# A change to a kernel

A Trainium2 kernel in raw Bass. Each change is traced through the code before it is run; then its result is given, and at the end why.

## The inputs

From the reference program:

~~~python
D_MODEL = 1024
BATCH = 1
SEQ = 256
DEPTH = 2
CTX_LEN = 256
GRID_W = 64
HEAD_DIM = 64
SSM_WIDTH = 512
SSM_GROUP = 16
SSM_GROUPS = SSM_WIDTH // SSM_GROUP
SSM_STATE = 64
DT_MIN = 0.001
DT_MAX = 0.1
GQA_HEADS = 8
GQA_KV_HEADS = 2
GQA_WIDTH = GQA_HEADS * HEAD_DIM
GQA_KV_WIDTH = GQA_KV_HEADS * HEAD_DIM
NA_HEADS = 8
NA_WIDTH = NA_HEADS * HEAD_DIM
NA_WIN_H = 8
NA_WIN_W = 16
Q_BLOCK = 128
ROPE_BASE = 10000.0
N_BRANCH = 3
IN_WIDTHS = (SSM_WIDTH, GQA_WIDTH, GQA_KV_WIDTH, GQA_KV_WIDTH, NA_WIDTH, NA_WIDTH, NA_WIDTH, N_BRANCH * D_MODEL)
IN_WIDTH = sum(IN_WIDTHS)
N_EXPERTS = 16
N_EXPERT_GROUPS = 4
EXPERTS_PER_GROUP = N_EXPERTS // N_EXPERT_GROUPS
TOP_K = 2
EXPERT_FF = 512
NORM_EPS = 1e-6
kernel_name = "hybrid_s5_gqa_natten_moe_dit"
~~~

The reference program's inputs, by name, type and shape:

~~~text
x: float32 [1, 256, 1024]
c: float32 [1, 1024]
ctx: float32 [1, 256, 1024]
c_ctx: float32 [1024]
w_mod: float32 [2, 1024, 6144]
b_mod: float32 [2, 6144]
norm1_g: float32 [2, 1024]
norm2_g: float32 [2, 1024]
w_in: float32 [2, 1024, 5888]
ssm_lam_re: float32 [2, 2, 32, 64]
ssm_lam_im: float32 [2, 2, 32, 64]
ssm_log_dt: float32 [2, 2, 32]
ssm_b_re: float32 [2, 2, 32, 64, 16]
ssm_b_im: float32 [2, 2, 32, 64, 16]
ssm_c_re: float32 [2, 2, 32, 16, 64]
ssm_c_im: float32 [2, 2, 32, 16, 64]
ssm_d: float32 [2, 512]
ssm_w_glu: float32 [2, 512, 512]
gqa_q_norm_g: float32 [2, 64]
gqa_k_norm_g: float32 [2, 64]
na_rpb: float32 [2, 8, 15, 31]
w_branch: float32 [2, 3, 512, 1024]
w_out: float32 [2, 1024, 1024]
router_w: float32 [1024, 16]
router_b: float32 [16]
moe_w_gate: float32 [2, 16, 1024, 512]
moe_w_up: float32 [2, 16, 1024, 512]
moe_w_down: float32 [2, 16, 512, 1024]
final_norm_g: float32 [1024]
~~~

## The kernel

This version passes the check below. Parts that the changes do not touch are left out, as marked.

~~~python
import math
from contextlib import ExitStack
import numpy as np
import concourse.bass as bass
from concourse import mybir
F32 = mybir.dt.float32
ALU = mybir.AluOpType
ACT = mybir.ActivationFunctionType
AX = mybir.AxisListType
P = 128
D = 1024
KD = D // P
CTX, LAT = 256, 256
NTOK = CTX + LAT
LAYERS = 2
GRID_W = 64
# ... lines 17 to 19 left out
WID = 512
KW = WID // P
WIN_W = 16
RPB_ROWS, RPB_COLS = 15, 31
RPB_PAD = 2 * GRID_W - 1
NGRP, GRP, NST = 32, 16, 64
STEP = P // GRP
NCH = NTOK // STEP
NCC = CTX // STEP
GQ = 4
NQ = NGRP // GQ
NPOS = 2 * STEP + 1
NEXP, EGRP = 16, 4
KF = 4
EPS = 1e-6
FAR = 1e30
ROUND = 12582912.0
SLOT = 2048
RING = 6
# ... lines 39 to 46 left out
S = []
for _parts in PARTS:
# ... lines 49 to 51 left out
        _at += _n
    _s["moe"] = _at
# ... lines 54 to 61 stand in the diff
        out[name] = slice(at, at + n)
        at += n
    return out, at
MISC, N_MISC = columns(("bmod", 48), ("n1", KD), ("n2", KD), ("qg", 1), ("kg", 1))
SSM, N_SSM = columns(("lre", NGRP), ("lim", NGRP), ("ldt", NGRP), ("bre", NGRP * GRP), ("bim", NGRP * GRP),
                     ("cre", NGRP * GRP), ("cim", NGRP * GRP))
# ... lines 68 to 79 stand in the diff
            for br in range(2) for i in range(KW) for half in range(2)
            for q0 in range(0 if layer == 0 else CTX, NTOK, P)]
LAG = 3
# ... lines 83 to 122 left out
class Link:
    def __init__(self, eng, sem):
        self.eng, self.sem, self.n = eng, sem, 0
    def __call__(self, ins, more=0):
        self.n += 1
        ins.then_inc(self.sem, 1)
        self.eng.wait_ge(self.sem, self.n + more)
def spread(ap, axis, n):
    v = ap.unsqueeze(axis)
    shape = list(v.shape)
    shape[axis] = n
    return v.broadcast_to(shape)
def backbone(nc, xT, wpack, misc, ssm, dskip, rpb, const, late, outT):
    ctx = ExitStack()
    with ctx:
        def sb(name, shape):
            return ctx.enter_context(nc.sbuf_tensor(name, shape, F32))
        def sem(name):
            return ctx.enter_context(nc.semaphore(name))
        def sems(name, n):
# ... lines 143 to 148 stand in the diff
        con = sb("con", [P, N_CON])
        mis = sb("mis", [P, LAYERS, N_MISC])
        qa = sb("qa", [P, KW, NTOK])
        ka = sb("ka", [P, NTOK])
        va = sb("va", [P, NTOK // P, P])
        qn = sb("qn", [P, KW, NTOK])
        kn = sb("kn", [P, KW, NTOK])
        vn = sb("vn", [P, NTOK // P, WID])
# ... lines 157 to 159 left out
        mrow = sb("mrow", [P, 512])
        rstd = sb("rstd", [P, NTOK])
        qsq = sb("qsq", [P, NTOK])
        qrs = rstd
# ... lines 164 to 170 stand in the diff
            n = int(np.prod(shape))
            assert start + n <= ARENA, (start, shape)
            v = arena[0:parts, start:start + n]
            if len(shape) > 1:
                names = "abcd"[:len(shape)]
                v = v.rearrange(f"p ({' '.join(names)}) -> p {' '.join(names)}", **dict(zip(names, shape)))
            return v, start + n
# ... lines 178 to 194 left out
        zs, _ = cut(SSM["bre"].start, [GQ, (NPOS - 2) * GRP], parts=GRP)
# ... lines 196 to 202 left out
        probs, a5 = cut(a4, [LAG + 1, NTOK])
        pt, a5 = cut(a5, [2, NTOK // P, P])
        yt, a5 = cut(a5, [KW, STEP * NCH])
        z, a5 = cut(a5, [KW, NTOK])
        mg, _ = cut(a3, [KD, NTOK])
# ... lines 208 to 229 stand in the diff
        tile_full, tile_free = sems("tile_full", BANKS), sems("tile_free", BANKS)
        turn_full, turn_free = sems("turn_full", 2), sems("turn_free", 2)
        out_full, out_free = sems("out_full", 2), sems("out_free", 2)
        dve_link, act_link, pool_link = sem("dve_link"), sem("act_link"), sem("pool_link")
        csil_zero, csil_done, mod_done = sem("csil_zero"), sem("csil_done"), sem("mod_done")
        sq_done, root_done, hx_done, h_done = sem("sq_done"), sem("root_done"), sem("hx_done"), sem("h_done")
        ssm_in = sem("ssm_in")
        u_out, ug_in, y_out, y_in = sem("u_out"), sem("ug_in"), sem("y_out"), sem("y_in")
        wm_done, scan_done = sem("wm_done"), sem("scan_done")
        trig_in, trig_out = sem("trig_in"), sem("trig_out")
        pow_done, cp_done, zd_done, tm_in = sem("pow_done"), sem("cp_done"), sem("zd_done"), sem("tm_in")
        qsq_done, qroot_done, qnorm_done, rope_done = (
            sem("qsq_done"), sem("qroot_done"), sem("qnorm_done"), sem("rope_done"))
        bias_in, bias_done = sem("bias_in"), sem("bias_done")
        max_done, inv_done, prob_done = sem("max_done"), sem("inv_done"), sem("prob_done")
# ... lines 245 to 260 stand in the diff
        def s_(name):
            return sm[:, SSM[name]]
        def bank(job):
            return tile_ps[:, JOB[job] % BANKS, :]
        def wait_full(eng, job, beyond=0):
            n = JOB[job]
            eng.wait_ge(tile_full[n % BANKS], n // BANKS + 1 + beyond)
        def wait_taken(eng, job, beyond=0):
            n = JOB[job]
            eng.wait_ge(tile_free[n % BANKS], n // BANKS + 1 + beyond)
        def wait_bank(pe, job, beyond=0):
# ... lines 272 to 276 left out
        def free(job, ins):
            ins.then_inc(tile_free[JOB[job] % BANKS], 1)
# ... lines 279 to 303 stand in the diff
            sp.dma_start(con[:], const_dram).then_inc(const_in, 16)
            sp.dma_start(mis[:], misc.rearrange("l p n -> p l n")).then_inc(const_in, 16)
            sp.dma_start(x[:], xT.rearrange("(k p) n -> p k n", p=P)).then_inc(const_in, 16)
            def load(dst, arrived, n):
                src = wpack[n] if isinstance(n, int) else wpack[bass.ds(n, 1)].rearrange("a p n -> (a p) n")
                sp.dma_start(dst, src).then_inc(arrived, 16)
# ... lines 310 to 316 stand in the diff
                    for n in range(RING):
                        sp.wait_ge(slot_used, (i - 1) * RING + (base + n + 1))
                        load(ring[:, n, :], slot_in[n], i * RING + (first + n))
                for n in range(n_static // RING * RING, n_static):
                    sp.wait_ge(slot_used, base + n - RING + 1)
                    load(ring[:, n % RING, :], slot_in[n % RING], first + n)
                for n in range(RING):
                    held = (n_static - 1 - n) // RING * RING + n
                    sp.wait_ge(slot_used, base + held + 1)
                    load(ring[:, n, :], slot_in[n], first + n_static + n)
                for o in range(2):
                    sp.wait_ge(out_free[o], (l + 1) * KW)
                sp.wait_ge(glu_done, (l + 1) * KW)
# ... lines 330 to 341 stand in the diff
            sp.wait_ge(stored, 16 * KD)
        @block.tensor
        def _(pe):
            def mm(out, lhsT, rhs, start=True, stop=True):
                return nc.tensor.matmul(out, lhsT, rhs, start=start, stop=stop)
            def slot(l, n, parts=KD):
                pe.wait_ge(slot_in[n % RING], 16 * (loads_before(l, n % RING) + n // RING + 1))
# ... lines 349 to 370 left out
            def modulation(l, n, first_slot, at, release=1):
                job = (l, "mr", n)
                wait_bank(pe, job)
                for half in range(2):
                    w = slot(at, first_slot + half, 4)
                    for k in range(4):
                        ins = mm(bank(job)[32 * k:32 * k + 32, :], csil[:, 4 * half + k, :], w[:, k, :],
                                 half == 0, half == 1)
                        if k == 0 and (release or half):
                            ins.then_inc(slot_used, 1 if half else release)
# ... lines 381 to 388 left out
            def projection(job, c0):
                l, kind, m = (*job, 0)[:3]
                at = S[l]
# ... lines 392 to 407 left out
            for l in range(LAYERS):
                c0 = 0 if l == 0 else CTX
                at = S[l]
# ... lines 411 to 489 left out
                for n in range(len(us) + LAG + 1):
                    if n < len(us):
                        br, i, half, q0, nk = us[n]
# ... lines 493 to 526 left out
                for hf in range(2):
                    for b in range(3):
                        n = at["mix"] + (hf * 3 + b) * 3
                        for m in range(KW):
                            w = slot(l, n + (0 if m < 2 else 2))
                            first = hf + b == 0
# ... lines 533 to 548 left out
                tiles = range(c0 // P, NTOK // P)
# ... lines 550 to 560 left out
                pe.wait_ge(chosen, l + 1)
# ... lines 562 to 564 left out
                for t in tiles:
                    product(job, [(c("model_mean"), pick[:, s]) for s in tiles if s < t] +
                            [(lat_[:, LATE["before"]], pick[:, t])],
                            bank(job)[:, t * NEXP:(t + 1) * NEXP], 0, t == tiles[0], False)
                product(job, [(c("model_mean"), pick[:, t]) for t in tiles], bank(job)[:, 64:64 + NEXP], 0, False)
# ... lines 570 to 633 stand in the diff
            A = nc.scalar.activation
            link = Link(act, act_link)
            def copy(job, out, src):
                wait_full(act, job)
                free(job, nc.scalar.copy(out, src))
            def squares(nn, c0, ready):
                for k in range(KD):
                    ready(k)
                    A(h[:, k, c0:], x[:, k, c0:], ACT.Square).then_inc(sq_done, 1)
            def root(nn, job, c0):
                wait_taken(act, job)
                A(rstd[:, c0:], rstd[:, c0:], ACT.Sqrt).then_inc(root_done, 1)
# ... lines 646 to 653 left out
            def copy_rows(l, n):
                at = mod_order.index((l, n))
                if at:
                    wait_full(act, (*mod_order[at - 1][:1], "mc", mod_order[at - 1][1]))
                copy((l, "mr", n), mrow[:], bank((l, "mr", n)))
            def copy_projection(job, c0):
                l, kind, m = (*job, 0)[:3]
# ... lines 661 to 673 left out
            def trigonometry(l):
                act.wait_ge(ssm_in, 32 * (l + 1))
                A(t8[:, 0], s_("ldt"), ACT.Exp).then_inc(trig_out, 1)
                act.wait_ge(trig_in, 2 * l + 1)
                A(t8[:, 1], t8[:, 1], ACT.Exp).then_inc(trig_out, 1)
                act.wait_ge(trig_in, 2 * l + 2)
                A(t8[:, 4], t8[:, 2], ACT.Sin).then_inc(trig_out, 1)
                A(t8[:, 5], t8[:, 2], ACT.Sin, scale=0.5).then_inc(trig_out, 1)
# ... lines 682 to 689 left out
            def head_squares(l, m, c0):
                t = c0 if m < KW else 0
                src = qa[:, m, t:] if m < KW else ka[:, t:]
                if m == 0:
                    for i in range(KW):
                        wait_taken(act, (l, "qa", i))
# ... lines 696 to 698 left out
                A(qsq[:, t:], src, ACT.Square).then_inc(qsq_done, 1)
            act.wait_ge(const_in, 48)
            act.wait_ge(csil_zero, 1)
            A(csil[:, :, 0:2], c("c").rearrange("p (k s) -> p k s", s=2), ACT.Silu).then_inc(csil_done, 1)
# ... lines 703 to 709 stand in the diff
                if l == 0:
# ... lines 711 to 737 left out
                for q in range(NQ + 1):
# ... lines 739 to 753 left out
                    if q <= KW:
                        t = c0 if q < KW else 0
                        wait_taken(act, (l, "qk_ms", q))
                        A(qrs[:, t:], qrs[:, t:], ACT.Sqrt).then_inc(qroot_done, 1)
# ... lines 758 to 767 left out
                for n in range(len(us) + LAG + 2):
# ... lines 769 to 785 left out
                    if B >= 0 and us[B][2:4] == (1, NTOK - P):
# ... lines 787 to 789 left out
                        nc.scalar.copy(bo[1 + br][:, i, c0:], out_ps[:, O % 2, c0:]).then_inc(out_free[O % 2], 1)
# ... lines 791 to 796 left out
                act.dma_start(lat_, late).then_inc(late_in, 16)
# ... lines 798 to 815 left out
                A(rt[:, 3, c0 // P:], rt[:, 2, c0 // P:], ACT.Exp).then_inc(re_done, 1)
# ... lines 817 to 845 stand in the diff
            job = (l, "st", q)
            gs = slice(q * GQ, (q + 1) * GQ)
# ... lines 848 to 853 left out
        def _(dve):
            link = Link(dve, dve_link)
            TT, TS, STT, CP = dve.tensor_tensor, dve.tensor_scalar, dve.scalar_tensor_tensor, dve.tensor_copy
            def discretise(l):
# ... lines 858 to 867 left out
                TS(th, th, PI_BELOW, -PI_BELOW, ALU.min, ALU.max).then_inc(trig_in, 1)
# ... lines 869 to 922 left out
                CP(a8s[:, 1, 1], a8i).then_inc(pow_done, 1)
# ... lines 924 to 932 left out
            def route(l, c0):
                t0 = c0 // P
                T = NTOK // P - t0
                R = lambda k, n=NEXP: rt[:, k, t0:, 0:n]
# ... lines 937 to 939 left out
                def first_max(out, src, n, m, tmp):
                    link(dve.tensor_reduce(col(m), src, AX.X, ALU.max))
                    link(TT(R(tmp, n), src, wide(col(m), n), ALU.is_equal))
                    iota = spread(c("iota")[:, 0:n], 1, T)
                    link(STT(R(tmp, n), R(tmp, n), -64.0, iota, ALU.mult, ALU.add))
                    link(dve.tensor_reduce(col(m), R(tmp, n), AX.X, ALU.min))
                    link(TT(out, R(tmp, n), wide(col(m), n), ALU.is_equal))
# ... lines 947 to 951 left out
                TT(R(2), R(0), wide(col(1), NEXP), ALU.subtract).then_inc(rl_done, 1)
# ... lines 953 to 958 left out
                one = lambda e: s4[:, :, :, e]
# ... lines 960 to 969 left out
                first_max(Q(16), Q(15), EGRP, 17, 18)
                in_g = spread(Q(16), 3, EGRP)
                r19 = R(19).rearrange("p t (g e) -> p t g e", e=EGRP)
                r20 = R(20).rearrange("p t (g e) -> p t g e", e=EGRP)
# ... lines 974 to 1012 stand in the diff
                v = mods[:, l].rearrange("p a k s -> p (a k) s")[:, 4 * n:4 * n + 4]
                wait_full(dve, job)
                free(job, TT(v, bank(job)[:, 0:8].rearrange("p (t s) -> p t s", s=2),
                             spread(mis[:, l, MISC["bmod"]][:, 4 * n:4 * n + 4], 2, 2), ALU.add))
# ... lines 1017 to 1024 left out
            for l in range(LAYERS):
                c0 = 0 if l == 0 else CTX
                segs = range(c0 // CTX, 2)
                ms = lambda k: mis[:, l, MISC[k]]
                mod = mods[:, l]
# ... lines 1030 to 1043 left out
                for q in range(NQ):
# ... lines 1045 to 1054 left out
                    TT(wm[:, 1], wm[:, 1], wtmp, ALU.add).then_inc(wm_done, 1)
# ... lines 1056 to 1059 left out
                for i in range(NCH):
                    now, nxt = st[:, :, :, i], st[:, :, :, i + 1]
# ... lines 1062 to 1094 left out
                for n in range(len(us) + LAG + 1):
                    if n < len(us):
                        br, i, half, q0, nk = us[n]
# ... lines 1098 to 1123 left out
                for n, (hf, b, m) in enumerate((hf, b, m) for hf in range(2) for b in range(3) for m in range(KW)):
# ... lines 1125 to 1130 left out
                    else:
# ... lines 1132 to 1140 left out
                        TT(out, out, v, ALU.add).then_inc(mix_done, 1)
# ... lines 1142 to 1150 left out
                    wait_taken(dve, (l, "wo", m))
                rms(2 * l + 1, (l, "ms2"), c0)
# ... lines 1153 to 1185 stand in the diff
                    .then_inc(fin_done, 1)
        @block.gpsimd
        def _(pool):
            link = Link(pool, pool_link)
            TT = pool.tensor_tensor
            pool.memset(csil[:], 0.0).then_inc(csil_zero, 1)
            pool.wait_ge(const_in, 48)
            for l in range(LAYERS):
                pool.wait_ge(pow_done, l + 1)
                wait_full(pool, (l, "st", NQ - 1))
                wait_full(pool, (l, "wt", NQ - 1, 1))
                cre, cim = (s_(k).rearrange("p (g h) -> p g h", h=GRP) for k in ("cre", "cim"))
                for q in range(NQ):
# ... lines 1199 to 1206 left out
                    link(TT(o0, o0, ctmp, ALU.add))
                    link(TT(o1, pv[1], cv[0], ALU.mult))
# ... lines 1209 to 1214 stand in the diff
                        pool.wait_ge(bias_in, 16 * GRID_H ** 2 * (l + 1))
                        for qt in range(2):
                            b = bias[:, qt].rearrange("p h r c -> p (h r) c")
                            TT(b, b, spread(c("far_cols"), 1, HEADS * GRID_H), ALU.add).then_inc(bias_done, 1)
                    N, nk = n_before[l] + n, us[n][4]
# ... lines 1220 to 1225 stand in the diff
    out[:, CON["head_mean"]] = np.kron(np.eye(P // HD), np.full((HD, HD), 1 / HD))
    out[:, CON["model_mean"]] = 1 / D
# ... lines 1228 to 1242 left out
    first = np.clip(cq - WIN_W // 2, 0, GRID_W - WIN_W)
# ... lines 1244 to 1251 left out
def pack_weights(w_mod, w_in, ssm_w_glu, w_branch, w_out, moe_w_gate, moe_w_up, moe_w_down):
    def by_col(w):
        n = w.shape[1] // 256
        return w.reshape(KD, P, n, 256).transpose(2, 1, 0, 3).reshape(n, P, SLOT)
    def by_half(w):
        n = w.shape[1] // 512
        return w.reshape(KW, P, n, 512).transpose(2, 1, 0, 3).reshape(n, P, SLOT)
# ... lines 1259 to 1262 left out
    slots = []
    for l in range(LAYERS):
# ... lines 1265 to 1271 left out
        branch = [by_half(w_branch[l, 0]), by_half(w_branch[l, 1][pair]), by_half(w_branch[l, 2])]
        for hf in range(2):
            for b in range(3):
# ... lines 1275 to 1281 stand in the diff
           ssm_lam_re, ssm_lam_im, ssm_log_dt, ssm_b_re, ssm_b_im, ssm_c_re, ssm_c_im,
           ssm_d, ssm_w_glu, gqa_q_norm_g, gqa_k_norm_g, na_rpb, w_branch, w_out,
           router_w, router_b, moe_w_gate, moe_w_up, moe_w_down, final_norm_g):
# ... lines 1285 to 1291 left out
    tiles = lambda v: np.asarray(v).reshape(LAYERS, -1, P).transpose(0, 2, 1)
# ... lines 1293 to 1307 left out
    rpb[..., side:side + RPB_COLS] = na_rpb
    lay["rpb"] = np.repeat(rpb[:, :, :, None, :], GRID_W, 3)
# ... lines 1310 to 1316 stand in the diff
    for name, a in lay.items():
        arrays[f"in_{name}"] = np.ascontiguousarray(a)
        args.append(nc.dram_tensor(f"in_{name}", a.shape, F32, kind="ExternalInput").ap())
# ... lines 1320 to 1323 left out
~~~

## The check

Each version is built for the chip and then run in the instruction-level simulator with its race detector on. The run must end, and the outputs must be finite and agree with the reference within bounds. A version can fail by a data race, a semaphore race, a deadlock, NaN or inf, wrong values, a read of memory that it has not written, or a refusal by the build. The simulator fills memory that was never written with NaN and refuses most reads of bytes that still belong to an earlier tile.

## Change 1, to the kernel above

~~~diff
--- before.py
+++ after.py
@@ -54,8 +54,14 @@
     S.append(_s)
 FIRST = [sum(S[k]["moe"] + NEXP * RING for k in range(l)) for l in range(LAYERS)]
 USED = [sum(S[k]["moe"] for k in range(l)) for l in range(LAYERS)]
-TURNS = NEXP // 2
-BS = 128
+BS = 64
+MAXBLK = 32
+SHELVES = 3
+def shelf(e):
+    if e == NEXP - 1:
+        return 1, NEXP // SHELVES
+    return e % SHELVES, e // SHELVES
+ON_RING = sum(shelf(e)[0] == 0 for e in range(NEXP))
 def columns(*sizes):
     at, out = 0, {}
     for name, n in sizes:
@@ -68,12 +74,13 @@
 CON, N_CON = columns(("ident", P), ("head_mean", P), ("model_mean", P), ("rot", P), ("cos", LAT), ("sin", LAT),
                      ("iota", NEXP), ("far_cols", GRID_W), ("rw", KD * NEXP), ("rb", NEXP), ("fg", KD),
                      ("c", 2 * KD), ("rows", 2))
-LATE, N_LATE = columns(("before", P), ("slots", NTOK))
+LATE, N_LATE = columns(("before", P))
 TWO_PI_1 = 6.28125
 TWO_PI_2 = float(np.float32(2 * math.pi - TWO_PI_1))
 TWO_PI_3 = 2 * math.pi - TWO_PI_1 - TWO_PI_2
 PI_BELOW = 3.1415925
-R_PICK, R_SLOT, R_SHARE = 0, 22, 23
+R_PICK, R_FIRST, R_SECOND, R_SHARE = 0, 21, 22, 23
+R_ROW, R_PART = 9, 4
 BANKS = 4
 def attention_units(layer):
     return [(br, i, half, q0, CTX if q0 < CTX else NTOK)
@@ -143,6 +150,8 @@
             return [sem(f"{name}{i}") for i in range(n)]
         u_dram = nc.dram_tensor("u_scratch", [WID, STEP, NCH], F32, kind="Internal").ap()
         y_dram = nc.dram_tensor("y_scratch", [WID, STEP, NCH], F32, kind="Internal").ap()
+        sorted_in = nc.dram_tensor("sorted_in", [MAXBLK * BS, D], F32, kind="Internal").ap()
+        sorted_out = nc.dram_tensor("sorted_out", [MAXBLK * BS, D], F32, kind="Internal").ap()
         x = sb("x", [P, KD, NTOK])
         h = sb("h", [P, KD, NTOK])
         ring = sb("ring", [P, RING, SLOT])
@@ -164,7 +173,8 @@
         qrt = sb("qrt", [P, LAT])
         qg8 = sb("qg8", [P, 1])
         smx = sb("smx", [P, 3, 64])
-        tab = ctx.enter_context(nc.sbuf_tensor("tab", [P, 2 * NEXP + 1], mybir.dt.int32))
+        tab = ctx.enter_context(nc.sbuf_tensor("tab", [P, NEXP + 1], mybir.dt.int32))
+        rows = ctx.enter_context(nc.sbuf_tensor("rows", [P, 2, NTOK // P], mybir.dt.int32))
         ARENA = 19264
         arena = sb("arena", [P, ARENA])
         def cut(start, shape, parts=P):
@@ -208,22 +218,27 @@
         sig, a6 = cut(a4, [2, NTOK])
         prod, a6 = cut(a6, [2, NTOK])
         lat_, _ = cut(a5 - 2 * KW * NTOK, [N_LATE])
-        ht, a7 = cut(0, [NTOK // P, D])
-        rt, a7 = cut(a7, [24, NTOK // P, NEXP])
-        sel, a7 = cut(a7, [NTOK // P, BS])
-        selw, a7 = cut(a7, [NTOK // P, BS])
-        hs, a7 = cut(a7, [KD, BS])
-        sg, a7 = cut(a7, [KF, BS])
-        hid, a7 = cut(a7, [KF, BS])
-        yT, a7 = cut(a7, [KD, BS])
-        ys, a7 = cut(a7, [D])
-        sw, a7 = cut(a7, [NTOK])
-        assert a7 <= a5 - 2 * KW * NTOK and a5 - 2 * KW * NTOK + N_LATE <= ARENA - 2 * SLOT
-        twin = [v[:].rearrange("p k n -> p (k n)") for v in (qa, qn, kn, vn)]
+        rt, a7 = cut(0, [24, NTOK // P, NEXP])
+        hrow, a7 = cut(a7, [D], parts=BS)
+        hsT, a7 = cut(a7, [KD, BS])
+        hid, a7 = cut(a7, [WID], parts=BS)
+        hidT, a7 = cut(a7, [KF, BS])
+        ysb, a7 = cut(a7, [WID])
+        third = ARENA - 6 * SLOT
+        assert a7 <= third
+        ht, _ = cut(third, [NTOK // P, D])
+        flat = lambda v: v[:].rearrange("p k n -> p (k n)")
+        twin = [flat(v) for v in (qa, qn, kn, vn)]
         twin += [arena[:, ARENA - k * SLOT:ARENA - (k - 1) * SLOT] for k in (2, 1)]
+        rest = [arena[:, third + k * SLOT:third + (k + 1) * SLOT] for k in range(4)]
+        rest += [flat(h)[:, k * SLOT:(k + 1) * SLOT] for k in range(2)]
+        pair_rows = [[twin[t][:, j * D:(j + 1) * D] for t in range(NTOK // P)] for j in range(2)]
         tile_ps = ctx.enter_context(nc.psum_tensor("tile_ps", [P, BANKS, 512], F32))
         turn_ps = ctx.enter_context(nc.psum_tensor("turn_ps", [P, 2, 512], F32))
         out_ps = ctx.enter_context(nc.psum_tensor("out_ps", [P, 2, 512], F32))
+        gu_bank = [tile_ps[:, 0, 0:256], turn_ps[:, 0, 0:256]]
+        hid_bank = [tile_ps[:, 2, 0:2 * BS], turn_ps[:, 1, 0:2 * BS]]
+        rows_bank, y_bank = tile_ps[:, 1, :], tile_ps[:, 3, :]
         const_in = sem("const_in")
         slot_in = sems("slot_in", RING)
         slot_used = sem("slot_used")
@@ -245,16 +260,16 @@
         gelu_done, glu_done, mix_done = sem("gelu_done"), sem("glu_done"), sem("mix_done")
         rl_done, re_done, chosen, route_done, late_in = (
             sem("rl_done"), sem("re_done"), sem("chosen"), sem("route_done"), sem("late_in"))
-        twin_in = sems("twin_in", RING)
+        twin_in, rest_in = sems("twin_in", RING), sems("rest_in", RING)
+        spread_out, filled = sem("spread_out"), sem("filled")
         per_block = lambda name: [sem(f"{name}_{l}") for l in range(LAYERS)]
-        eq_done, sel_done = per_block("eq_done"), per_block("sel_done")
-        gather_full, hs_done = per_block("gather_full"), per_block("hs_done")
+        hrow_in, turned_in, hsT_done = per_block("hrow_in"), per_block("turned_in"), per_block("hsT_done")
         gu_full, sg_done, hid_done = per_block("gu_full"), per_block("sg_done"), per_block("hid_done")
-        down_full, yT_done = per_block("down_full"), per_block("yT_done")
-        yt_full, ys_done = per_block("yt_full"), per_block("ys_done")
-        w_full, sw_done = per_block("w_full"), per_block("sw_done")
-        add_full = [sems(f"add_full{l}_", 2) for l in range(LAYERS)]
-        add_done = [sems(f"add_done{l}_", 2) for l in range(LAYERS)]
+        turned_hid, hidT_done = per_block("turned_hid"), per_block("hidT_done")
+        down_full, y_taken, rows_out = per_block("down_full"), per_block("y_taken"), per_block("rows_out")
+        rows_in = sems("rows_in", NTOK // P)
+        half_sum, pair_sum, turned_sum, moe_done = (
+            sem("half_sum"), sem("pair_sum"), sem("turned_sum"), sem("moe_done"))
         fin_done, stored = sem("fin_done"), sem("stored")
         def c(name):
             return con[:, CON[name]]
@@ -279,25 +294,24 @@
         def static_loads(l, p):
             return (S[l]["moe"] - 1 - p) // RING + 1
         def loads_before(l, p):
-            return sum(static_loads(k, p) + TURNS for k in range(l))
+            return sum(static_loads(k, p) + ON_RING for k in range(l))
         def before(eng, e):
-            return eng.value_load(tab[0:1, e:e + 1] if isinstance(e, int) else tab[0:1, bass.ds(e, 1)],
-                                  min_val=0, max_val=NEXP + 2 * NTOK // BS)
-        def each_block(eng, i, odd, body):
-            base = before(eng, i * 2 + odd)
-            count = eng.value_load(tab[0:1, bass.ds(i * 2 + (odd + NEXP + 1), 1)], min_val=1, max_val=NTOK // BS)
-            with eng.Fori(0, count) as b:
-                body(b, base + b)
-        def wait_added(eng, l):
-            total = before(eng, NEXP)
-            for o in range(2):
-                eng.wait_ge(add_done[l][o], total * 4 + 5)
+            return eng.value_load(tab[0:1, e:e + 1], min_val=min(e, 1) * e, max_val=MAXBLK - 1)
+        def shelf_slots(e):
+            return (ring_slots, twin, rest)[shelf(e)[0]]
+        def shelf_in(l, e, n):
+            on, turn = shelf(e)
+            if on == 0:
+                return slot_in[n], 16 * (loads_before(l, n) + static_loads(l, n) + turn + 1)
+            per_layer = sum(shelf(k)[0] == on for k in range(NEXP))
+            return (twin_in, rest_in)[on - 1][n], 16 * (l * per_layer + turn + 1)
+        ring_slots = [ring[:, n, :] for n in range(RING)]
         const_dram = const
         units = [attention_units(l) for l in range(LAYERS)]
         mod_order = [(k[0], k[2]) for k in JOB if k[1:2] == ("mr",)]
         n_before = [0, len(units[0])]
         n_lat = [sum(u[0] == 1 and u[3] >= CTX for u in us) for us in units]
-        LOADS = 4
+        n_spread = [2 * NTOK // P, 2 * NTOK // P + 2 * LAT // P]
         block = ctx.enter_context(nc.Block())
         @block.sync
         def _(sp):
@@ -310,7 +324,7 @@
             for l in range(LAYERS):
                 first, n_static, base = FIRST[l], S[l]["moe"], USED[l]
                 if l:
-                    sp.wait_ge(down_full[l - 1], before(sp, NEXP - 1) * 2)
+                    sp.wait_ge(down_full[l - 1], before(sp, NEXP - SHELVES) * 2)
                 for n in range(RING):
                     load(ring[:, n, :], slot_in[n], first + n)
                 with sp.Fori(1, n_static // RING) as i:
@@ -330,12 +344,16 @@
                 for n in range(RING):
                     load(twin[n], twin_in[n], first + n_static + RING + n)
                 sp.wait_ge(route_done, l + 1)
-                with sp.Fori(1, TURNS) as i:
-                    for odd in range(2):
-                        sp.wait_ge(down_full[l], before(sp, i * 2 + (odd - 1)) * 2)
-                        for n in range(RING):
-                            load(twin[n] if odd else ring[:, n, :], (twin_in if odd else slot_in)[n],
-                                 i * (2 * RING) + (first + n_static + odd * RING + n))
+                sp.wait_ge(spread_out, 16 * n_spread[l])
+                for e in range(2, NEXP):
+                    if e >= SHELVES:
+                        last = before(sp, e - 1 if e == NEXP - 1 else e - SHELVES + 1)
+                    for n in range(RING):
+                        if e >= SHELVES and n == 0:
+                            sp.wait_ge(gu_full[l], last * 4)
+                        if e >= SHELVES and n == 4:
+                            sp.wait_ge(down_full[l], last * 2)
+                        load(shelf_slots(e)[n], shelf_in(l, e, n)[0], first + n_static + e * RING + n)
             for m in range(KD):
                 sp.wait_ge(fin_done, m + 1)
                 sp.dma_start(outT[m * P:(m + 1) * P, :], h[:, m, CTX:]).then_inc(stored, 16)
@@ -570,64 +588,68 @@
                 for j in [(l, "rank")] + [(l, "ht", t, n) for t in tiles for n in range(2)]:
                     wait_taken(pe, j)
                 pe.wait_ge(route_done, l + 1)
-                def turn_outputs(r):
-                    for o in range(2):
-                        pe.wait_ge(add_done[l][o], r * 4 + 1)
-                    pe.wait_ge(yT_done[l], r * 2 + 2)
-                    for m in range(KD):
-                        ins = nc.tensor.transpose(turn_ps[:, m // 4, (m % 4) * P:(m % 4 + 1) * P], yT[:, m, :],
-                                                  c("ident"))
-                    ins.then_inc(yt_full[l], 1)
-                def add_outputs(r):
-                    pe.wait_ge(ys_done[l], r + 1)
-                    for m in range(KD):
-                        pe.wait_ge(add_done[l][m % 2], r * 4 + (m // 2 + 1))
-                        mm(turn_ps[:, m % 2, c0:], ys[:, m * P:(m + 1) * P], sw[:, c0:])\
-                            .then_inc(add_full[l][m % 2], 1)
-                def block_products(w, b, r):
-                    pe.wait_ge(sw_done[l], r + 1)
-                    pe.wait_ge(sel_done[l], r + 1)
+                def turn_rows(ks):
+                    for k in ks:
+                        ins = nc.tensor.transpose(rows_bank[:, k * BS:(k + 1) * BS], hrow[:, k * P:(k + 1) * P],
+                                                  c("ident")[0:BS, 0:BS])
+                    return ins
+                def turn_hidden(half):
+                    for f in (0, 1):
+                        ins = nc.tensor.transpose(hid_bank[half][:, f * BS:(f + 1) * BS],
+                                                  hid[:, (2 * half + f) * P:(2 * half + f + 1) * P],
+                                                  c("ident")[0:BS, 0:BS])
+                    ins.then_inc(turned_hid[l], 1)
+                def arrived(e, n):
+                    pe.wait_ge(*shelf_in(l, e, n))
+                    return shelf_slots(e)[n]
+                def gate_up(e, r, half):
+                    wg, wu = (arrived(e, half * 2 + n).rearrange("p (k n) -> p k n", k=KD) for n in range(2))
                     for k in range(KD):
-                        for t in tiles:
-                            ins = mm(tile_ps[:, k // 4, (k % 4) * BS:(k % 4 + 1) * BS],
-                                     ht[:, t, k * P:(k + 1) * P], sel[:, t], t == tiles[0], t == tiles[-1])
-                        if k % 4 == 3:
-                            ins.then_inc(gather_full[l], 1)
-                    turn_outputs(r)
-                    pe.wait_ge(hs_done[l], r * 2 + 2)
-                    for f in range(2 * KF):
-                        wf = w[2 * (f % KF // 2) + f // KF].rearrange("p (k n) -> p k n", k=KD)
-                        for k in range(KD):
-                            ins = mm(tile_ps[:, 2 + f // KF, (f % KF) * BS:(f % KF + 1) * BS],
-                                     wf[:, k, (f % 2) * P:(f % 2 + 1) * P], hs[:, k], k == 0, k == KD - 1)
-                        if f % KF == KF - 1:
-                            ins.then_inc(gu_full[l], 1)
-                    add_outputs(r)
-                    for t in tiles:
-                        ins = nc.tensor.transpose(tile_ps[:, 0, t * P:(t + 1) * P], selw[:, t], c("ident"))
-                    ins.then_inc(w_full[l], 1)
-                    pe.wait_ge(hid_done[l], r + 1)
-                    for m in range(KD):
-                        wd = w[4 + m // 4].rearrange("p (k n) -> p k n", k=KF)
-                        for k in range(KF):
-                            ins = mm(out_ps[:, m // 4, (m % 4) * BS:(m % 4 + 1) * BS],
-                                     wd[:, k, (m % 4) * P:(m % 4 + 1) * P], hid[:, k], k == 0, k == KF - 1)
-                        if m % 4 == 3:
-                            ins.then_inc(down_full[l], 1)
-                with pe.Fori(0, TURNS) as i:
-                    for odd in range(2):
-                        for n in range(RING):
-                            if odd:
-                                pe.wait_ge(twin_in[n], i * 16 + 16 * (l * TURNS + 1))
-                            else:
-                                pe.wait_ge(slot_in[n], i * 16 + 16 * (loads_before(l, n) + static_loads(l, n) + 1))
-                        w = twin if odd else [ring[:, n, :] for n in range(RING)]
-                        each_block(pe, i, odd, lambda b, r: block_products(w, b, r))
-                total = before(pe, NEXP)
-                turn_outputs(total)
-                add_outputs(total)
-                for o in range(2):
-                    pe.wait_ge(add_done[l][o], total * 4 + 5)
+                        if half == 1 and k == KD - 1:
+                            pe.wait_ge(hrow_in[l], r * 16 + 32)
+                        g = mm(gu_bank[half][BS:P], hsT[:, k], wg[:, k], k == 0, k == KD - 1)
+                        if half == 1 and k == KD - 1:
+                            pe.wait_ge(hid_done[l], r * 2 + 1)
+                        u = mm(gu_bank[half][0:BS], hsT[:, k], wu[:, k], k == 0, k == KD - 1)
+                    g.then_inc(gu_full[l], 1)
+                    u.then_inc(gu_full[l], 1)
+                def down(e, r, half):
+                    wd = arrived(e, 4 + half).rearrange("p (k n) -> p k n", k=2)
+                    pe.wait_ge(hidT_done[l], r * 2 + (half + 1))
+                    for f in range(2):
+                        for n in range(2):
+                            if (half, f, n) == (0, 1, 1):
+                                pe.wait_ge(hid_done[l], r * 2 + 2)
+                            ins = mm(y_bank[n * BS:(n + 1) * BS], hidT[:, 2 * half + f],
+                                     wd[:, f, n * 512:(n + 1) * 512], half + f == 0, half + f == 2)
+                            if half + f == 2:
+                                ins.then_inc(down_full[l], 1)
+                pe.wait_ge(hrow_in[l], 16)
+                turn_rows(range(KD)).then_inc(turned_in[l], 1)
+                now = 0
+                for e in range(NEXP):
+                    after = before(pe, e + 1)
+                    with pe.Fori(now, after) as r:
+                        pe.wait_ge(hsT_done[l], r + 1)
+                        gate_up(e, r, 0)
+                        gate_up(e, r, 1)
+                        turn_hidden(0)
+                        turn_rows(range(4))
+                        pe.wait_ge(y_taken[l], r + 1)
+                        down(e, r, 0)
+                        turn_hidden(1)
+                        turn_rows(range(4, KD)).then_inc(turned_in[l], 1)
+                        down(e, r, 1)
+                    now = after
+                for n, t in enumerate(tiles):
+                    at = l * NTOK // P + n
+                    pe.wait_ge(pair_sum, at + 1)
+                    if n >= 2:
+                        pe.wait_ge(moe_done, l * NTOK // P + n - 1)
+                    for k in range(KD):
+                        ins = nc.tensor.transpose((turn_ps, out_ps)[n % 2][:, k // 4, k % 4 * P:(k % 4 + 1) * P],
+                                                  pair_rows[1][t][:, k * P:(k + 1) * P], c("ident"))
+                    ins.then_inc(turned_sum, 1)
             mean_square((LAYERS, "ms"), 2 * LAYERS, CTX)
         @block.scalar
         def _(act):
@@ -703,7 +725,7 @@
             for l in range(LAYERS):
                 c0 = 0 if l == 0 else CTX
                 if l:
-                    wait_added(act, l - 1)
+                    act.wait_ge(moe_done, NTOK // P)
                 act.dma_start(sm, ssm[l]).then_inc(ssm_in, 16)
                 act.dma_start(dsk.rearrange("p a b -> p (a b)"), dskip[l]).then_inc(ssm_in, 16)
                 squares(2 * l, 0, lambda k: None)
@@ -817,29 +839,27 @@
                 for t in range(c0 // P, NTOK // P):
                     for n in range(2):
                         copy((l, "ht", t, n), ht[:, t, n * 512:(n + 1) * 512], bank((l, "ht", t, n)))
-                def copy_outputs(r):
-                    act.wait_ge(yt_full[l], r + 1)
-                    nc.scalar.copy(ys.rearrange("p (a n) -> p a n", a=2), turn_ps[:]).then_inc(ys_done[l], 1)
-                def block_copies(b, r):
+                act.wait_ge(route_done, l + 1)
+                act.wait_ge(filled, 32)
+                with act.Fori(0, before(act, NEXP)) as r:
+                    for half in range(2):
+                        act.wait_ge(gu_full[l], r * 4 + (2 * half + 2))
+                        A(hid[:, half * 256:(half + 1) * 256], gu_bank[half][BS:P], ACT.Silu).then_inc(sg_done[l], 1)
+                    for half in range(2):
+                        act.wait_ge(turned_hid[l], r * 2 + (half + 1))
+                        nc.scalar.copy(hidT[:, 2 * half:2 * half + 2].rearrange("p k n -> p (k n)"), hid_bank[half])\
+                            .then_inc(hidT_done[l], 1)
+                    act.wait_ge(rows_out[l], r * 32 + 32)
+                    act.wait_ge(down_full[l], r * 2 + 2)
+                    nc.scalar.copy(ysb, y_bank).then_inc(y_taken[l], 1)
+                    act.wait_ge(y_taken[l], r + 2)
                     for n in range(2):
-                        act.wait_ge(gather_full[l], r * 2 + (n + 1))
-                        nc.scalar.copy(hs[:, 4 * n:4 * n + 4].rearrange("p k n -> p (k n)"), tile_ps[:, n, :])\
-                            .then_inc(hs_done[l], 1)
-                    copy_outputs(r)
-                    act.wait_ge(gu_full[l], r * 2 + 1)
-                    A(sg.rearrange("p k n -> p (k n)"), tile_ps[:, 2, :], ACT.Silu).then_inc(sg_done[l], 1)
-                    act.wait_ge(w_full[l], r + 2)
-                    nc.scalar.copy(sw[:, c0:], tile_ps[:, 0, c0:]).then_inc(sw_done[l], 1)
-                    for n in range(2):
-                        act.wait_ge(down_full[l], r * 2 + (n + 1))
-                        nc.scalar.copy(yT[:, 4 * n:4 * n + 4].rearrange("p k n -> p (k n)"), out_ps[:, n, :])\
-                            .then_inc(yT_done[l], 1)
-                act.wait_ge(route_done, l + 1)
-                with act.Fori(0, TURNS) as i:
-                    for odd in range(2):
-                        each_block(act, i, odd, block_copies)
-                copy_outputs(before(act, NEXP))
-            wait_added(act, LAYERS - 1)
+                        act.dma_start(sorted_out[bass.ds(r * BS, BS)][:, n * 512:(n + 1) * 512],
+                                      ysb[n * BS:(n + 1) * BS]).then_inc(rows_out[l], 16)
+                for n, t in enumerate(range(c0 // P, NTOK // P)):
+                    act.wait_ge(rows_in[t], 32 * (l + 1 if t >= CTX // P else 1))
+                    nc.scalar.mul(pair_rows[0][t], pair_rows[0][t], rt[:, R_PART, t, 0:1]).then_inc(half_sum, 1)
+            act.wait_ge(moe_done, (NTOK + LAT) // P)
             squares(2 * LAYERS, CTX, lambda k: None)
             root(2 * LAYERS, (LAYERS, "ms"), CTX)
         def into_steps(dve, link, l, q):
@@ -974,39 +994,43 @@
                 link(TS(r19, in_g, FAR, FAR, ALU.mult, ALU.subtract))
                 link(TT(r20, s4, in_g, ALU.mult))
                 link(TT(R(20), R(20), R(19), ALU.add))
-                first_max(R(21), R(20), NEXP, 17, 18)
-                link(STT(R(20), R(21), -3 * FAR, R(20), ALU.mult, ALU.add))
-                first_max(R(22), R(20), NEXP, 17, 18)
-                TT(R(R_PICK), R(21), R(22), ALU.add).then_inc(chosen, 1)
+                first_max(R(R_FIRST), R(20), NEXP, 17, 18)
+                link(STT(R(20), R(R_FIRST), -3 * FAR, R(20), ALU.mult, ALU.add))
+                first_max(R(R_SECOND), R(20), NEXP, 17, 18)
+                TT(R(R_PICK), R(R_FIRST), R(R_SECOND), ALU.add).then_inc(chosen, 1)
                 dve.wait_ge(chosen, l + 1)
                 link(TT(R(6), R(6), R(R_PICK), ALU.mult))
                 link(dve.tensor_reduce(col(4), R(6), AX.X, ALU.add))
                 link(dve.reciprocal(col(5), col(4)))
                 link(TT(R(R_SHARE), R(6), wide(col(5), NEXP), ALU.mult))
+                both = lambda k, n=NEXP: rt[:, k:k + 2, t0:, 0:n]
+                picks = both(R_FIRST)
+                for j in range(2):
+                    link(TT(R(7 + j), R(R_SHARE), R(R_FIRST + j), ALU.mult))
+                link(dve.tensor_reduce(both(R_PART, 1), both(7), AX.X, ALU.add))
                 job = (l, "rank")
                 wait_full(dve, job)
-                link(TS(R(R_SLOT), bank(job)[:, t0 * NEXP:(NTOK // P) * NEXP].rearrange("p (t e) -> p t e", e=NEXP),
-                        float(D), 1000.0, ALU.mult, ALU.add))
-                n_blk, total = rt[:, 1, 0, :], rt[:, 2, 0, :]
+                n_blk, total, base = rt[:, 1, 0, :], rt[:, 2, 0, :], rt[:, 11, 0, :]
+                link(TS(R(13), bank(job)[:, t0 * NEXP:(NTOK // P) * NEXP].rearrange("p (t e) -> p t e", e=NEXP),
+                        float(D), None, ALU.mult))
                 link(TS(n_blk, bank(job)[:, 64:64 + NEXP], D / BS, (BS - 1) / (2 * BS), ALU.mult, ALU.add))
                 free(job, TS(n_blk, n_blk, ROUND, None, ALU.add))
                 wait_taken(dve, job)
                 link(TS(n_blk, n_blk, ROUND, 1.0, ALU.subtract, ALU.max))
-                link(TT(R(R_SLOT), R(R_SLOT), R(R_PICK), ALU.mult))
-                link(TS(R(R_SLOT), R(R_SLOT), 1000.0, None, ALU.subtract))
                 ones = rt[:, 3, 0, :]
                 link(dve.memset(ones, 1.0))
                 link(dve.tensor_tensor_scan(total, ones, n_blk, 0.0, ALU.mult, ALU.add))
+                link(TT(base, total, n_blk, ALU.subtract))
+                link(TS(base, base, float(BS), None, ALU.mult))
+                link(TT(R(13), R(13), spread(base, 1, T), ALU.add))
+                for j in range(2):
+                    link(TT(R(7 + j), R(13), R(R_FIRST + j), ALU.mult))
+                link(dve.tensor_reduce(both(R_ROW, 1), both(7), AX.X, ALU.add))
+                link(CP(rows[:, :, t0:], rt[:, R_ROW:R_ROW + 2, t0:, 0]))
                 link(dve.memset(tab[:, 0:1], 0))
-                link(CP(tab[:, 1:NEXP + 1], total))
-                link(CP(tab[:, NEXP + 1:], n_blk))
-                for n in range(2):
-                    dve.memset(yT[:, 4 * n:4 * n + 4], 0.0).then_inc(yT_done[l], 1)
-                dve.memset(sw, 0.0).then_inc(sw_done[l], 1)
-                dve.memset(sel[:, 0], 0.0).then_inc(w_full[l], 1)
-                dve.memset(sel[:, 1], 0.0).then_inc(add_done[l][0], 1)
-                dve.memset(sel[:, 2], 0.0).then_inc(add_done[l][1], 1)
-                dve.memset(sel[:, 3], 0.0).then_inc(route_done, 1)
+                dve.memset(rt[:, 20, 0], 0.0).then_inc(rows_out[l], 32)
+                dve.memset(rt[:, 20, 1], 0.0).then_inc(y_taken[l], 1)
+                CP(tab[:, 1:NEXP + 1], total).then_inc(route_done, 1)
                 dve.wait_ge(route_done, l + 1)
             def modulation_block(l, n):
                 job = (l, "mc", n)
@@ -1153,33 +1177,34 @@
                 normalise(2 * l + 1, c0)
                 route(l, c0)
                 T = (NTOK - c0) // P
-                S = lambda v: v[:, c0 // P:]
-                def add_outputs(r):
-                    for m in range(KD):
-                        dve.wait_ge(add_full[l][m % 2], r * 4 + (m // 2 + 1))
-                        for s in segs:
-                            t = slice(s * CTX, (s + 1) * CTX)
-                            ins = STT(x[:, m, t], turn_ps[:, m % 2, t], mod[:, 5, m, s:s + 1], x[:, m, t],
-                                      ALU.mult, ALU.add)
-                        ins.then_inc(add_done[l][m % 2], 1)
-                def block_steps(e, b, r):
-                    one = lambda k: rt[:, k, c0 // P:, bass.ds(e, 1)].broadcast_to([P, T, BS])
-                    slots = spread(lat_[:, bass.ds(b * BS + LATE["slots"].start, BS)], 1, T)
-                    dve.wait_ge(w_full[l], r + 1)
-                    TT(S(sel), slots, one(R_SLOT), ALU.is_equal).then_inc(eq_done[l], 1)
-                    dve.wait_ge(eq_done[l], r + 1)
-                    TT(S(selw), S(sel), one(R_SHARE), ALU.mult).then_inc(sel_done[l], 1)
-                    dve.wait_ge(sg_done[l], r + 1)
-                    dve.wait_ge(gu_full[l], r * 2 + 2)
-                    TT(hid.rearrange("p k n -> p (k n)"), tile_ps[:, 3, :],
-                       sg.rearrange("p k n -> p (k n)"), ALU.mult).then_inc(hid_done[l], 1)
-                    add_outputs(r)
-                with dve.Fori(0, TURNS) as i:
-                    for odd in range(2):
-                        e = i * 2 + odd
-                        each_block(dve, i, odd, lambda b, r: block_steps(e, b, r))
-                add_outputs(before(dve, NEXP))
-                wait_added(dve, l)
+                def copy_rows_in(r):
+                    dve.wait_ge(turned_in[l], r + 1)
+                    CP(hsT.rearrange("p k n -> p (k n)"), rows_bank).then_inc(hsT_done[l], 1)
+                copy_rows_in(0)
+                with dve.Fori(0, before(dve, NEXP)) as r:
+                    for half in range(2):
+                        dve.wait_ge(sg_done[l], r * 2 + (half + 1))
+                        v = hid[:, half * 256:(half + 1) * 256]
+                        TT(v, gu_bank[half][0:BS], v, ALU.mult).then_inc(hid_done[l], 1)
+                    copy_rows_in(r + 1)
+                def add_rows(n):
+                    at = l * NTOK // P + n
+                    t = c0 // P + n
+                    dve.wait_ge(turned_sum, at + 1)
+                    for k in range(KD):
+                        xt = x[:, k, t * P:(t + 1) * P]
+                        ins = STT(xt, (turn_ps, out_ps)[n % 2][:, k // 4, k % 4 * P:(k % 4 + 1) * P],
+                                  mod[:, 5, k, t * P // CTX:t * P // CTX + 1], xt, ALU.mult, ALU.add)
+                    ins.then_inc(moe_done, 1)
+                for n in range(T):
+                    t = c0 // P + n
+                    dve.wait_ge(half_sum, l * NTOK // P + n + 1)
+                    STT(pair_rows[1][t], pair_rows[1][t], rt[:, R_PART + 1, t, 0:1], pair_rows[0][t],
+                        ALU.mult, ALU.add).then_inc(pair_sum, 1)
+                    if n:
+                        add_rows(n - 1)
+                add_rows(T - 1)
+                dve.wait_ge(moe_done, l * NTOK // P + T)
             rms(2 * LAYERS, (LAYERS, "ms"), CTX)
             for k in range(KD):
                 STT(h[:, k, CTX:], x[:, k, CTX:], c("fg")[:, k:k + 1], rstd[:, CTX:], ALU.mult, ALU.mult)\
@@ -1209,6 +1234,10 @@
                     link(TT(ctmp, pv[0], cv[1], ALU.mult))
                     TT(o1, o1, ctmp, ALU.subtract).then_inc(cp_done, 1)
                     pool.wait_ge(cp_done, l * NQ + q + 1)
+                if l == 0:
+                    for v in (sorted_in, sorted_out):
+                        pool.dma_start(v, wpack[0:MAXBLK * BS * D // (P * SLOT)]
+                                       .rearrange("n p (a d) -> (n p a) d", d=D)).then_inc(filled, 16)
                 us = units[l]
                 for n in range(len(us)):
                     if n == 3 * len(us) // 8:
@@ -1220,6 +1249,30 @@
                     pool.wait_ge(inv_done, N + 1)
                     v = probs[:, N % (LAG + 1), 0:nk]
                     pool.tensor_scalar(v, v, smx[:, 2, N % 64:N % 64 + 1], None, ALU.mult).then_inc(prob_done, 1)
+                c0 = 0 if l == 0 else CTX
+                tiles = range(c0 // P, NTOK // P)
+                pool.wait_ge(filled, 32)
+                pool.wait_ge(route_done, l + 1)
+                for t in tiles:
+                    for n in range(2):
+                        wait_taken(pool, (l, "ht", t, n))
+                    for j in range(2):
+                        pool.indirect_dma_start(sorted_in, bass.IndirectOffsetOnAxis(ap=rows[:, j, t:t + 1], axis=0),
+                                                ht[:, t, :], None).then_inc(spread_out, 16)
+                pool.wait_ge(spread_out, 16 * n_spread[l])
+                n_blocks = before(pool, NEXP)
+                pool.dma_start(hrow, sorted_in[0:BS]).then_inc(hrow_in[l], 16)
+                with pool.Fori(1, n_blocks + 1) as r:
+                    pool.wait_ge(turned_in[l], r)
+                    pool.dma_start(hrow, sorted_in[bass.ds(r * BS, BS)]).then_inc(hrow_in[l], 16)
+                pool.wait_ge(hrow_in[l], n_blocks * 16 + 16)
+                pool.wait_ge(rows_out[l], n_blocks * 32 + 32)
+                TT(rt[:, 20, 2, 0:1], rt[:, R_ROW, c0 // P, 0:1], rt[:, R_ROW + 1, c0 // P, 0:1], ALU.add)
+                for t in tiles:
+                    for j in range(2):
+                        pool.indirect_dma_start(pair_rows[j][t], None, sorted_out,
+                                                bass.IndirectOffsetOnAxis(ap=rows[:, j, t:t + 1], axis=0))\
+                            .then_inc(rows_in[t], 16)
 def constants(c, c_ctx, router_w, router_b, final_norm_g):
     out = np.zeros((P, N_CON), np.float32)
     out[:, CON["ident"]] = np.eye(P)
@@ -1275,7 +1328,8 @@
                 slots += [gates[b][2 * hf:2 * hf + 1], branch[b][hf:hf + 1], gates[b][2 * hf + 1:2 * hf + 2]]
         slots.append(by_col(w_out[l]))
         for e in range(NEXP):
-            g, u, d = by_col(moe_w_gate[l, e]), by_col(moe_w_up[l, e]), by_half(moe_w_down[l, e])
+            g, u = by_col(moe_w_gate[l, e]), by_col(moe_w_up[l, e])
+            d = moe_w_down[l, e].reshape(2, 2, P, D).transpose(0, 2, 1, 3).reshape(2, P, SLOT)
             slots += [g[0:1], u[0:1], g[1:2], u[1:2], d]
     return np.concatenate(slots)
 def kernel(x, c, ctx, c_ctx, w_mod, b_mod, norm1_g, norm2_g, w_in,
@@ -1310,7 +1364,6 @@
     lay["const"] = constants(*(np.asarray(v) for v in (c, c_ctx, router_w, router_b, final_norm_g)))
     late = np.zeros((P, N_LATE), f32)
     late[:, LATE["before"]] = np.triu(np.ones((P, P)), 1) / D
-    late[:, LATE["slots"]] = np.arange(NTOK)
     lay["late"] = late
     nc = bacc.Bacc("TRN2", target_bir_lowering=False, num_devices=1)
     arrays, args = {}, []
~~~

### Trace

1. Hunks, in order.
- Constants: BS 128→64, MAXBLK 32, three "shelves" for expert weights. LATE loses "slots"; row indices R_FIRST, R_SECOND, R_ROW, R_PART are added.
- Buffers: DRAM `sorted_in`/`sorted_out`, int `rows`, a smaller `tab`, a new arena layout (`rt`, `hrow`, `hsT`, `hid`, `hidT`, `ysb`, `ht`, `rest`), `pair_rows` on the twins, and PSUM aliases.
- Semaphores: per-layer sets for the block loop, plus `rows_in`, `half_sum`, `pair_sum`, `turned_sum`, `moe_done`, `spread_out`, `filled`.
- SP: expert loads unrolled over e.
- PE: new block loop and final transposes. ACT: Silu, copies, store, scaling. DVE: row indices, hid product, additions. Pool: fill, scatter, block loads, gather.
- Packing: down weights split by rows.

2. Arena sums, in elements. 1536 (`rt`) + 1024 + 512 + 512 + 256 + 512 = 4352. `third` = 19264 − 12288 = 6976, so the assertion holds. `ht` covers 6976..11072, `rest[0..3]` covers 6976..15168, and the last two twins cover 15168..19264. The old assertion put `lat_` at 11264 or later, clear of `ht`. `rest` overlays `ht`, `lat_` and `h`; can it overwrite them early? SP first waits `spread_out` at 16·8 = 128 for layer 0 and 192 for layer 1 (8, then 4 more scatters). The scatters follow `wait_taken` of the "ht" jobs, which follow the PE reads of `h`, and `route_done` follows the rank product that reads `lat_`. Closed.

3. Block counts. n_blk = count/64 + 63/128, rounded: count 1 gives 0.508→1, 64 gives 1.492→1, 65 gives 2, and 0 is raised to 1. The total is at most 31 for 1024 rows over 16 experts. Pool loads block indices 0..n_blocks, so at most 31, and 31·64+64 = 2048 rows fits. `max_val=MAXBLK - 1` agrees.

4. Row numbers. `R(13)` is rank·D/D, an integer, plus base·64. `R(7+j)` masks it by pick and the reduction gives `R_ROW`. Shares go to rows 4 and 5, after `col(4)` and `col(5)` have been consumed through `link`. `rows` is copied, then `CP(tab...)` increments `route_done`; the steps that compute `rows` are linked or waited for. Do both picks of different tokens get distinct rows? The rank comes from `pick`, which contains both, so each (token, expert) pair is unique.

5. Padding rows. Would an unfilled row be NaN? `filled` covers all 2048 rows of both scratches: 8 slots × 262144 = 2048·1024 elements. Pool waits 32 before scattering and ACT waits 32 before storing. In layer 1 the stale rows are finite. This closes.

6. Shelves. Ring holds 0, 3, 6, 9, 12 (ON_RING 5); twin holds 1, 4, 7, 10, 13, 15; rest holds 2, 5, 8, 11, 14. For e=3 SP waits `gu_full` ≥ tab[1]·4 and later `down_full` ≥ tab[1]·2, so expert 0 is done. For e=15 it reads tab[14], through expert 13, the previous twin user. Layer 1's ring refill waits tab[13]·2, through expert 12, the last ring user. Each wait is for an expert whose loads were issued earlier, so no cycle forms. Per block PE adds 4 to `gu_full` and 2 to `down_full` (only half+f==2), matching.

7. PE block, r=0. `hrow_in` 16, eight transposes, `turned_in` 1; DVE copies, `hsT_done` 1. Pool r=1 waits `turned_in` 1 and loads block 1, `hrow_in` 32, which PE waits for in half 1. Transposes into bank 1 follow `hsT_done` ≥ 1, so DVE has left it. `turned_in` becomes 2 after `gate_up`'s reads of `hsT`, so DVE's rewrite is ordered.
Last trip r=n−1: PE waits n·16+16, Pool's last load gives exactly that, and DVE's final copy waits `turned_in` n+1, which PE supplies.

8. PSUM. Gate writes partitions 64..127 and up 0..63 of one bank; interleaved accumulation groups sit in different quadrants, which the Trainium skill's PSUM page says are independent. The same holds for `y_bank`'s two halves. ACT reads after counts 4r+2 and 4r+4, when both products of the half are complete; DVE reads after `sg_done`. Does the next block write bank 0 early? PE waited `hid_done` 2r+1 for half 0 and 2r+2 inside `down`. `hid_bank` reuse follows `hidT_done`; `y_bank` reuse follows `y_taken` r+1, seeded by DVE with 1. No bank is shared in time.

9. ACT buffers. `hid` half 0 of r+1 is rewritten after `turned_hid` of r; `hidT` after `down_full` 2r+2; `ysb` after `rows_out` 32r+32, seeded with 32. The stores wait `y_taken` r+2, after the copy. The seed puts 32 on a semaphore later used by DMAs; the Trainium skill's DMA page says a DMA semaphore must be 0 at first use. Nothing printed shows the simulator enforcing this, and the counts are consistent.

10. Gather. Pool waits `rows_out` n·32+32, hence all down products and stores, before writing qa, qn, kn, vn, which held expert 15's gate and up. `rows_in` waits are 32, then 64 for tiles 2 and 3. `half_sum`, `pair_sum` and `turned_sum` use l·4+n+1. For n=2 PE waits `moe_done` l·4+1, which `add_rows(0)` gives before DVE blocks on `add_rows(1)`. Totals 4 and 6 match ACT's waits.

11. The unsignalled Pool `TT(rt[:, 20, 2, 0:1], ...)` writes arena element 1312, and `sm`, if it starts at the arena's start (line left out), is reloaded over it in layer 1. Could that race? The write precedes the gathers on Pool's own queue. The gathers' `rows_in` leads through ACT and DVE to `moe_done`, then to `act.dma_start(sm...)`. No increment of the TT itself is in that chain, so it rests on Pool generating the descriptors after the TT. The chain is long in time, but the strict ordering is not proved.

12. Several scatters to `sorted_in` are in flight together. Their rows are disjoint by step 4; a detector working on the whole tensor would object, but one working on real addresses would not.

13. Operand legality. Silu moves partitions 64..127 to 0..63 with 64 lanes. `nc.scalar.mul` takes a [P,1] operand, and an ACTIVATE's scale may be a per-partition pointer. Down packing `(half, f, P, D)` matches `hidT[:, 2*half+f]`. Transposes use a 64×64 identity for 64-partition inputs, which fits.

14. Weighing: loop counts, bank reuse and layouts all close. The riskiest new access is the gather into `pair_rows` over the twins, closed by `pool.wait_ge(rows_out[l], n_blocks * 32 + 32)`. The residue is the unsignalled Pool TT and the parallel scatters, both possible data races only. A pass is forecast.

Verdict before the run: it passes the check (chance of passing: 66 in 100).

### Result

The version failed with a data race.

~~~text
RaceCondition: Single-core race (core 0)
WRITE(arena) without proper synchronization with prior op READ(arena) which is Pool instruction #154, but this WRITE is only synchronized with Pool instructions through #122. The current op is SDMA packets on HWDGE queue of Activation (qActDynamicHW) engines 0,1,2,3,4,5,6,7,8,9,10,11,12,13,14,15 (#145 on engine 0).
Prior Instruction I-13148 :  PL TensorTensor wait:S[rows_out_0]>=R[Pool_tmp_13145] out=[dt.float32@arena_set+1312:[[19264, 128], [1, 1]]] in=[dt.float32@arena_set+576:[[19264, 128], [1, 1]], dt.float32@arena_set+640:[[19264, 128], [1, 1]]] op=AluOpType.add 
Current Instruction I-9028 : ACT DMACopy wait:S[moe_done]>=4 out=[dt.float32@arena_set:[[19264, 128], [1, 2144]]] in=[dt.float32@in_ssm_set+274432:[[2144, 128], [1, 2144]]] queue=qActDynamicHW mode=Copy oob_is_err=True cce_op=AluOpType.bypass single_packet=False ant_dge_precooked=True  update:S[ssm_in]+=16
~~~

## Trying a fix

Step 11 found it: Pool instruction #154, the add writing +1312, reads +576 and +640; the ACT DMA writing 2144 elements from +0 is synchronized only through Pool #122. The add needs a completion count that Pool awaits before the gathers, whose `rows_in` starts the chain to `moe_done`.

~~~diff
--- before.py
+++ after.py
@@ -1268,5 +1268,5 @@
                 pool.wait_ge(hrow_in[l], n_blocks * 16 + 16)
                 pool.wait_ge(rows_out[l], n_blocks * 32 + 32)
-                TT(rt[:, 20, 2, 0:1], rt[:, R_ROW, c0 // P, 0:1], rt[:, R_ROW + 1, c0 // P, 0:1], ALU.add)
+                link(TT(rt[:, 20, 2, 0:1], rt[:, R_ROW, c0 // P, 0:1], rt[:, R_ROW + 1, c0 // P, 0:1], ALU.add))
                 for t in tiles:
                     for j in range(2):
~~~

`link` counts the add on `pool_link` and holds Pool until it completes, so the gathers carry that completion through `rows_in`, `half_sum`, `pair_sum`, `turned_sum` and `moe_done` to the load of `sm`. The add runs once per layer, outside the runtime loop, so the Python count stays right. No space changes. The remaining risk is a fault later in layer 1 that this stop hid, since the first layer ran to its end; a pass is likelier than not. Chance of passing: 77 in 100.

The patched version passed the check.

The run confirms that a wait on the add's own count closes the conflict; the patched version was not run on a chip. The patch cures the fault: the gathers are issued only after the add is complete, so its reads and its write both precede the layer 1 load. It gives up only the overlap of the add with the gathers' issue.

## Why change 1 failed

The deciding rule, which the message's count and the passing patch bear out, is that a DMA which Pool issues later does not vouch for an earlier Pool compute instruction unless Pool has first waited for a completion that covers that instruction, or has executed an explicit drain after it. Before the change no printed Pool compute instruction on the arena went without a count after attention, and `wait_added` held the load back.

On a chip the effect of the failing version is unclear: the Trainium skill's GPSIMD page says consecutive Pool instructions are no barrier between the Q7 cores, and a pair of cores generates descriptors. A late write would spoil element 1312, inside `cre`; the long chain makes that unlikely (not run).

The trace in hindsight. Step 11 reached the fault and rightly left the ordering unproved; step 14 gave it away. Step 11 stated that "No increment of the TT itself is in that chain", yet step 14, which called the gather the riskiest new access, ranked this as a "residue" and forecast a pass, in effect assuming that Pool's queue order stands in for the TT's completion.

Step 11 also weighed only the write at 1312. The message reports the reads, at `R_ROW` and `R_ROW + 1`, which lie in the same region. The doubt about where `sm` starts had a printed hint: `zs` is cut at `SSM["bre"].start`, an offset taken from `sm`'s own columns.

The parallel scatters, the other residue in steps 12 and 14, stand unchanged in the patched version, which passed.

To carry over. When a change adds a Pool compute instruction without a `then_inc` on reused memory, check that some wait or explicit drain covers that instruction before the next access that conflicts with its reads or its write; the completion of a DMA issued later on Pool's queue did not count here.
